# A change to a kernel

A Trainium2 kernel in raw Bass. Each change is traced through the code before it is run; then its result is given, and at the end why.

## The inputs

From the reference program:

~~~python
D_MODEL = 1024
BATCH = 1
SEQ = 256
DEPTH = 2
DEC_BATCH = 1
DEC_SEQ = 64
PAST_LEN = 256
CHUNK = 64
Q_BLOCK = 128
EPS = 1e-6
NEG_INF = -1e30
H_A = 4
DK_A = 32
DV_A = 64
GLA_RANK = 16
GLA_TAU = 16.0
H_D = 4
DK_D = 64
DV_D = 128
H_R = 4
DK_R = 64
DV_R = 64
ROPE_BASE = 10000.0
D_FF = 2816
W_GLA = H_A * DV_A
W_DIFF = H_D * DV_D
W_RET = H_R * DV_R
D_MIX = W_GLA + W_DIFF + W_RET
IN_SPLITS = (GLA_RANK, H_A * DK_A, H_A * DK_A, W_GLA, W_GLA,
             2 * H_D * DK_D, 2 * H_D * DK_D, W_DIFF,
             H_R * DK_R, H_R * DK_R, W_RET, W_RET)
D_IN = 3344
kernel_name = 'hymba_gla_diff_retention_macaron_step'
_drawn_inputs = setup_inputs
def setup_inputs(seed: int = 0) -> dict:
    key = jax.random.key(seed)
    ks = jax.random.split(key, 24)
    f32 = jnp.float32
    def nrm(k, shape, scale):
        return jax.random.normal(k, shape, f32) * scale
    def gain(k, shape):
        return 1.0 + 0.05 * jax.random.normal(k, shape, f32)
    return {
        'x_prompt': nrm(ks[0], (BATCH, SEQ, D_MODEL), 1.0),
        'x_sample': nrm(ks[1], (DEC_BATCH, DEC_SEQ, D_MODEL), 1.0),
        'cache_diff_k': nrm(ks[2], (DEPTH, DEC_BATCH, PAST_LEN, H_D, 2 * DK_D), 1.0),
        'cache_diff_v': nrm(ks[3], (DEPTH, DEC_BATCH, PAST_LEN, H_D, DV_D), 1.0),
        'state_gla': nrm(ks[4], (DEPTH, DEC_BATCH, H_A, DK_A, DV_A), 1.0),
        'state_ret': nrm(ks[5], (DEPTH, DEC_BATCH, H_R, DK_R, DV_R), 1.0),
        'ffn1_norm_pre': gain(ks[6], (DEPTH, D_MODEL)),
        'ffn1_w_up': nrm(ks[7], (DEPTH, D_MODEL, 2 * D_FF), D_MODEL ** -0.5),
        'ffn1_w_down': nrm(ks[8], (DEPTH, D_FF, D_MODEL), D_FF ** -0.5),
        'ffn1_norm_post': gain(ks[9], (DEPTH, D_MODEL)),
        'mix_norm_pre': gain(ks[10], (DEPTH, D_MODEL)),
        'w_in': nrm(ks[11], (DEPTH, D_MODEL, D_IN), D_MODEL ** -0.5),
        'w_gla_a2': nrm(ks[12], (DEPTH, GLA_RANK, H_A * DK_A), GLA_RANK ** -0.5),
        'b_gla_a': nrm(ks[13], (DEPTH, H_A * DK_A), 0.1),
        'gla_norm': gain(ks[14], (DEPTH, H_A, DV_A)),
        'diff_lambda': nrm(ks[15], (DEPTH, 4, DK_D), 0.1),
        'diff_subln': gain(ks[16], (DEPTH, DV_D)),
        'ret_norm': gain(ks[17], (DEPTH, H_R, DV_R)),
        'w_out': nrm(ks[18], (DEPTH, D_MIX, D_MODEL), D_MIX ** -0.5),
        'mix_norm_post': gain(ks[19], (DEPTH, D_MODEL)),
        'ffn2_norm_pre': gain(ks[20], (DEPTH, D_MODEL)),
        'ffn2_w_up': nrm(ks[21], (DEPTH, D_MODEL, 2 * D_FF), D_MODEL ** -0.5),
        'ffn2_w_down': nrm(ks[22], (DEPTH, D_FF, D_MODEL), D_FF ** -0.5),
        'ffn2_norm_post': gain(ks[23], (DEPTH, D_MODEL)),
    }
def setup_inputs(seed=0):
    import zlib
    import numpy as np
    out = dict(_drawn_inputs(seed))
    spreads = {}
    factors = {'diff_lambda': 3.473}
    for name, (base, spread) in spreads.items():
        noise = np.random.default_rng([zlib.crc32(name.encode()), seed]).standard_normal(out[name].shape)
        drawn = base * np.exp(spread * noise) if base else spread * noise
        out[name] = jnp.asarray(drawn.astype(out[name].dtype))
    for name, factor in factors.items():
        out[name] = (out[name] * factor).astype(out[name].dtype)
    return out
~~~

## The kernel

This version passes the check below. Parts that the changes do not touch are left out, as marked.

~~~python
from contextlib import ExitStack
import numpy as np
import concourse.bass as bass
from concourse import mybir
F32 = mybir.dt.float32
F32R = mybir.dt.float32r
U8 = mybir.dt.uint8
ACT = mybir.ActivationFunctionType
ALU = mybir.AluOpType
AX = mybir.AxisListType
P = 128
DEPTH, D, D_FF, D_IN = 2, 1024, 2816, 3344
T_P, T_S, PAST = 256, 64, 256
T = T_P + T_S
KD = D // P
KF = D_FF // P
TOK = (0, 128, 192)
EPS = 1e-6
RANK, H, DK_A, DV_A, DK_D, DV_D, DK_R, DV_R = 16, 4, 32, 64, 64, 128, 64, 64
# ... lines 20 to 25 left out
N_UP, N_DOWN, N_MIX, N_OUT = 2 * KF, 3 * KD, 27, KD
U_F1, U_MIX = 0, N_UP + N_DOWN
U_OUT = U_MIX + N_MIX
# ... lines 29 to 45 left out
LEVELS = (128, 64, 32, 16, 8, 4, 2, 1, 0)
SPLITS = DKK + DV + (GV, GV + 1, RV, RV + 1)
ATT = [(h, b) for h in range(H) for b in range(3)]
KEYS = (1, 2, 3)
BIAS_AT = (0, 128, 384)
OPENING = 4
PIECES = 8
G_BANK = tuple(v if v < OPENING + 2 else (v - OPENING - 2) % 3 for v in range(N_MIX))
G_PRIOR = tuple(max([w for w in range(v) if G_BANK[w] == G_BANK[v]], default=None) for v in range(N_MIX))
def tile_steps(v, *cuts):
    at = (0,) + cuts + (KD,)
# ... lines 57 to 67 stand in the diff
       ("part", 14, 5, 8)]
    + [("tok", 0), ("att_s", 0)] + P8[15][:1] + [("tok", 4)] + P8[15][1:]
    + [("att_s", 1), ("att_a", 0), ("ret_s", 1)] + P8[16]
    + [("ret_state",), ("att_t", 0), ("att_s", 2), ("att_a", 1)] + P8[17][:1] + [("att_o", 0), ("ret_o", 0)] + P8[17][1:]
    + [("att_t", 1), ("att_s", 3), ("att_a", 2), ("ret_o", 1)] + P8[18][:1] + [("att_o", 1), ("ret_mu", 0)] + P8[18][1:]
    + [("att_t", 2), ("att_s", 4), ("att_a", 3), ("ret_mu", 1)] + P8[19][:1] + [("att_o", 2), ("tok", 1)] + P8[19][1:]
    + [("att_t", 3), ("tok", 5), ("att_s", 5), ("att_a", 4)] + P8[20][:1] + [("att_o", 3)] + P8[20][1:]
# ... lines 75 to 84 stand in the diff
       ("out", 4), ("out", 5), ("out", 6), ("out", 7)]
)
def milestones():
    pe, act, dve, pool = [], [], [], []
    for kind, *arg in SCHEDULE:
        n = arg[0] if arg else None
        if kind == "past":
            pe.append(f"kct{n}")
            act.append(f"kct{n}")
        elif kind in ("tok", "ret_kt"):
# ... lines 95 to 119 left out
        elif kind in ("gla_state", "ret_state"):
            pe.append(kind)
            dve.append(kind)
        elif kind in ("gla_o", "rot", "ret_s", "ret_o"):
# ... lines 124 to 145 left out
        elif kind == "stat":
            pe.append(f"ms_{n}")
        elif kind == "root":
            act.append(f"sqrt_{n}")
            dve.append(f"inv_{n}")
        elif kind == "gates":
            act.append("gates")
        elif kind == "spread":
            pe.append(f"spread{n}")
            dve.append(f"head{n}")
# ... lines 156 to 163 stand in the diff
    def add(name, a):
        at[name] = (sum(x.shape[1] for x in parts), a.shape[1])
        parts.append(a.astype(np.float32))
    r = np.arange(P)
    add("ident", np.eye(P))
    add("ones", np.ones((P, 1)))
    add("eps", np.full((P, 1), EPS))
    lam = 0.8 - 0.6 * np.exp(-0.3 * np.arange(DEPTH))
    add("lam", np.tile(np.concatenate([lam, 1.0 - lam])[None, :], (P, 1)))
    add("mean64", np.kron(np.eye(2), np.ones((64, 64))) / 64.0)
    add("head128", np.ones((P, 1)) / 128.0)
    rot = np.zeros((P, P))
# ... lines 176 to 209 left out
    add("mean", mean.reshape(P, -1))
    add("fold", r[:, None] % T_S == np.arange(T_S)[None, :])
    add("pick", pick.reshape(P, -1))
    masks, half = [], r // 64
    for c in LEVELS[2:]:
# ... lines 215 to 221 stand in the diff
    with ctx:
        def sb(name, shape, dt=F32):
            return ctx.enter_context(nc.sbuf_tensor(name, shape, dt))
# ... lines 225 to 227 left out
        raw = [sb(f"raw{s}", [P, KD * P]) for s in range(SLOTS)]
        w_h = [sb(f"w_h{s}", [P, KD * P], F32R) for s in range(SLOTS)]
        w_l = [nc.alloc_sbuf_tensor_at(f"w_l{s}", [P, KD * P], F32R, offset=raw0 + s * 4 * KD * P) for s in range(SLOTS)]
        x = sb("x", [P, KD, T])
        y = sb("y", [P, KD, T])
        NCONST = sum(n for _, n in table_at.values())
        FIRST = table_at["rot"][0]
        N_PAR = 16 * 10
# ... lines 236 to 242 stand in the diff
        gains = [par[:, l, 0:6 * KD].rearrange("p (a k) -> p a k", a=6) for l in range(DEPTH)]
        smalls = [par[:, l, 6 * KD:PARAMS] for l in range(DEPTH)]
        rs = sb("rs", [P, T])
        var = sb("var", [P, 4])
        inv = sb("inv", [P, 4])
        ssum = sb("ssum", [P, T])
        ssum_x = sb("ssum_x", [P, T])
        sq_2 = sb("sq_2", [P, 2 * T])
# ... lines 251 to 288 left out
        scores = place("scores", [P, H, 4, P])
        probs = place("probs", [P, 2, 4 * P])
        near = probs[:, :, :].rearrange("p s c -> p (s c)")[:, 0:H * 3 * 64].rearrange("p (h c) -> p h c", h=H)
# ... lines 292 to 294 left out
        decay = place("decay", [P, T])
# ... lines 296 to 313 left out
        ps = ctx.enter_context(nc.psum_tensor("ps", [P, 8, 512], F32))
        ps_g, ps_m = ps[:, 0:4, :], ps[:, 4:8, :]
        ps_stat, ps_rs = ps[:, 6, :], ps[:, 7, :]
        x_out = const[:, table_at["cos"][0]:table_at["cos"][0] + 3 * D].rearrange("p (i c) -> p i c", i=3)
        def half(i, hf):
            return i, slice(hf * 512, hf * 512 + 512)
        def slot(l, u):
            return (l * UNITS + u) % SLOTS
# ... lines 322 to 328 left out
        masks_loaded = sem("masks_loaded")
# ... lines 330 to 333 left out
        x_new = sem("x_new")
        y_norm = sem("y_norm")
        xn_hi, xn_lo = sem("xn_hi"), sem("xn_lo")
# ... lines 337 to 356 left out
        mem_set = sem("scores_zeroed")
# ... lines 358 to 365 left out
        def after(e, l, who, name):
            e.wait_ge(mix[who], l * len(MILESTONES[who]) + place_of[who][name])
# ... lines 368 to 372 left out
        def _(sp):
# ... lines 374 to 392 left out
            sp.dma_start(x_in[:, 0:2, :], ins["x_prompt"][0].rearrange("(i p) c -> p i c", p=P)).then_inc(x_loaded, 16)
            sp.dma_start(x_in[0:64, 2, :], ins["x_prompt"][0, TOK[2]:T_P, :]).then_inc(x_loaded, 16)
            sp.dma_start(x_in[64:128, 2, :], ins["x_sample"][0]).then_inc(x_loaded, 16)
# ... lines 396 to 418 left out
        def hi(act, l, u, i=0):
            if u >= UNITS:
                l, u = l + 1, u - UNITS
            if l < DEPTH:
                s, cols = slot(l, u), blocks_of(u) * P
                act.wait_ge(raw_in[s], 16 * i + landed(l, u))
                act.activation(w_h[s][:, 0:cols], raw[s][:, 0:cols], ACT.Copy).then_inc(w_hi, 1)
        def lo(dve, l, u, i=0):
            if u >= UNITS:
                l, u = l + 1, u - UNITS
            if l < DEPTH:
                s, cols = slot(l, u), blocks_of(u) * P
                dve.wait_ge(w_hi, 6 * i + (l * UNITS + u + 1))
                dve.tensor_tensor(w_l[s][:, 0:cols], raw[s][:, 0:cols], w_h[s][:, 0:cols], ALU.subtract).then_inc(w_lo, 1)
        @block.gpsimd
        def _(pool):
            def add_y(l, m):
                for k in range(1, KD):
                    pool.wait_ge(y_norm, (l * 3 + m) * KD + k + 1)
                    pool.tensor_tensor(x[:, k, :], x[:, k, :], y[:, k, :], ALU.add).then_inc(x_new, 1)
            def sum_x(l, n):
                for k in range(5, KD):
                    pool.wait_ge(sq_x, (l * 3 + n) * KD + k + 1)
                    if k > 5:
                        pool.wait_ge(x_add, (l * 3 + n) * 2 + k - 5)
                    i = pool.tensor_tensor(ssum_x[:, :], y[:, 4, :] if k == 5 else ssum_x[:, :], y[:, k, :], ALU.add)
                    i.then_inc(x_add if k < KD - 1 else x_sum_hi, 1)
            def dist(l, n):
                c = LEVELS[n]
# ... lines 448 to 455 left out
            def qk(l, n):
# ... lines 457 to 461 left out
                mark("pool", pool.tensor_tensor(qk_w[n % 2][:, :, cols], z[:, GQ:GQ + 2, cols], w.broadcast_to([P, 2, w.shape[2]]),
                                                ALU.mult), f"qk{n}")
            for v in range(2):
                lo(pool, 0, v)
            for l in range(DEPTH):
                sum_x(l, 0)
                if l == 0:
                    for i in range(PIECES):
                        pool.wait_ge(w_used, SLOTS + 8 + 5 * i)
                        a, b = FIRST + i * (NCONST - FIRST) // PIECES, FIRST + (i + 1) * (NCONST - FIRST) // PIECES
# ... lines 472 to 478 stand in the diff
                               ).then_inc(past_in, 16)
                pool.dma_start(vc[:, :, :], ins["cache_diff_v"][bass.ds(l, 1), 0].rearrange("a (i p) h d -> p (a i) (h d)", p=P)
                               ).then_inc(past_in, 16)
                pool.dma_start(s0_a[:, :], ins["state_gla"][bass.ds(l, 1), 0].rearrange("a h d v -> (a h d) v")
                               ).then_inc(past_in, 16)
                pool.dma_start(s0_r[:, :, :], ins["state_ret"][bass.ds(l, 1), 0].rearrange("a (j h) d v -> (a h d) j v", j=2)
# ... lines 485 to 490 stand in the diff
                        dist(l, 0)
                        dist(l, 1)
# ... lines 493 to 500 stand in the diff
                            dist(l, n + 2)
                    elif kind == "gla_state":
# ... lines 503 to 507 left out
                    elif kind == "tok" and n == 7:
                        after(pool, l, "act", "tok7")
# ... lines 510 to 527 left out
            for hf in range(2):
                r, c = half(2, hf)
                pool.wait_ge(y_scaled, hf + 1)
                pool.tensor_tensor(x_out[:, r, c], x_out[:, r, c], x_in[:, r, c], ALU.add).then_inc(y_last, 1)
# ... lines 532 to 534 left out
        def _(pe):
# ... lines 536 to 541 left out
            def tile_part(s, bank, k0, k1, order=range(KD), xh=xn_h, xl=xn_l):
                for i in range(k0, k1):
                    k = order[i]
                    mm = product(ps[:, bank, 0:T], s, k, xh[:, k, :], xl[:, k, :], i == 0, i == KD - 1)
                if k1 == KD:
                    mm.then_inc(w_used, 1)
            def opening_step(l, u0, n, i, order=range(KD), xh=xn_h, xl=xn_l):
                pe.wait_ge(xn_lo, (l * 4 + n) * KD + i + 1)
                for t in range(OPENING):
                    if i == 0:
# ... lines 552 to 561 stand in the diff
            def stat_y(l, m):
                pe.wait_ge(y_acc, (l * 3 + m + 1) * (KD - 1) + 2)
                for i in range(3):
                    pe.matmul(ps_stat[:, i:i + 1], ssum[:, TOK[i]:TOK[i] + P], C("ones")[:, 0:1], start=i == 0, stop=False,
                              skip_group_check=True)
                pe.wait_ge(y_sq, (l * 3 + m + 1) * KD)
                for i in range(3):
                    mm = pe.matmul(ps_stat[:, i:i + 1], sq[1][:, TOK[i]:TOK[i] + P], C("ones")[:, 0:1], start=False, stop=True,
                                   skip_group_check=True)
                mm.then_inc(ss_mm, 1)
            def spread(l, m):
# ... lines 573 to 580 left out
            def ffn(l, u0, g0, norm, n, m):
                def up_pair(i, q, free):
                    pe.wait_ge(w_lo, 6 * i + (l * UNITS + u0 + 2 * q + 2))
# ... lines 584 to 628 left out
            for k in range(KD):
                if k >= 3:
                    pe.wait_ge(x_new, k - 2)
# ... lines 632 to 639 left out
            def heads_out(bank, j, sc, v_tok, s0, q0):
# ... lines 641 to 644 left out
                for h in pair:
                    pe.matmul(out(h)[:, 0:256], v(h, 0), s(h)[:, 256:512], start=True, stop=False, skip_group_check=True)
                for h in pair:
                    pe.matmul(out(h)[:, 128:256], v(h, 1), s(h)[:, 0:128], start=False, stop=False, skip_group_check=True)
                for h in pair:
                    pe.matmul(out(h)[:, 256:320], v(h, 2), s(h)[:, 192:256], start=False, stop=False, skip_group_check=True)
                for h in pair:
                    mm = pe.matmul(out(h)[:, 256:320], s0(h), q0(h), start=False, stop=True, skip_group_check=True)
                return mm
            def shared_free(l, kind, n=""):
                i = SHARED.index((kind, n))
                if i:
                    who, name = READER[SHARED[i - 1][0]]
                    after(pe, l, who, f"{name}{SHARED[i - 1][1]}")
                else:
                    pe.wait_ge(evac, l * GROUPS + G_MIX + OPENING)
            def mixer_step(l, kind, n):
                bank3 = ps[:, 3, :]
                if kind == "past":
                    pe.wait_ge(past_in, (l + 1) * 64)
                    pe.wait_ge(evac, l * GROUPS + G_MIX + OPENING + n + 1)
# ... lines 666 to 710 left out
                elif kind == "gla_state":
# ... lines 712 to 715 left out
                    mark("pe", pe.matmul(ps[:, 4, 256:512], gk_tok[64:128, 2, :], gv_tok[64:128, 2, :], start=True, stop=True,
                                         skip_group_check=True), "gla_state")
# ... lines 718 to 729 left out
                elif kind == "ret_s":
# ... lines 731 to 734 left out
                    for at, w, si, ti, st in ((256, 256, 0, 0, True), (0, 128, P, P, False), (128, 128, TOK[2], TOK[2], False)):
                        for hh, bank in ((0, 3), (1, 7)):
                            r = half_rows(hh)
                            mm = pe.matmul(ps[:, bank, at:at + w], k[r, si:si + P], q[r, ti:ti + w], start=st, stop=at == 128,
                                           skip_group_check=True)
# ... lines 740 to 746 left out
                elif kind == "ret_state":
# ... lines 748 to 750 left out
                    for j in range(2):
                        c = slice(j * P, (j + 1) * P)
                        for i in range(2):
                            pe.matmul(bank3[:, 2 * j * P:(2 * j + 1) * P], rk_tok[:, i, c], rv_tok[:, i, c], start=i == 0, stop=i == 1,
                                      skip_group_check=True)
# ... lines 756 to 767 left out
                elif kind == "att_s":
# ... lines 769 to 776 left out
                    else:
                        for at, w in ((0, PAST), (PAST, P)):
                            for m in range(2):
                                r = half_rows(m)
                                kk = z[r, DKK[h], TOK[2]:T] if at else kc_t[r, h, :]
                                mm = pe.matmul(ps[r, 4, at:at + w], z[r, DQ[h], T_P:T], kk, start=True, stop=True,
                                               skip_group_check=True)
# ... lines 784 to 794 left out
                elif kind == "att_o":
                    h, b = ATT[n]
                    after(pe, l, "act", f"att_t{n}")
                    if b == 0:
                        after(pe, l, "act", f"tok{4 + h}")
                        after(pe, l, *(("act", f"att_o{n - 1}") if h else ("dve", "ret_s1")))
                    for kt in range(KEYS[b]):
                        v = vc[:, kt, h * P:(h + 1) * P] if b == 2 and kt < 2 else dv_tok[:, kt, h, :]
                        o, w = (slice(b * P, (b + 1) * P), P) if b < 2 else (slice(T_P, T), T_S)
                        mm = pe.matmul(ps[:, 7, o], v, probs_t[:, kt, 0:w], start=b == 0, stop=kt == b, skip_group_check=True)
# ... lines 805 to 813 stand in the diff
                            mm = pe.matmul(bank3[0:44, 0:T], C("mean")[:, 44 * q:44 * q + 44], z[:, q, :], start=q == rows[0],
                                           stop=q == rows[-1])
                    else:
                        for i in range(3):
                            mm = pe.matmul(ps[:, STAT_BANK[n], T + i:T + i + 1], z[:, STAT_OF[n], TOK[i]:TOK[i] + P], C("head128"), start=True, stop=True,
                                           skip_group_check=True)
                    mark("pe", mm, f"ms_{n}")
                elif kind == "spread":
# ... lines 822 to 827 left out
                    else:
                        for i in range(3):
                            mm = pe.matmul(ps[:, bank, TOK[i]:TOK[i] + P], inv_h[:, n - 4, i:i + 1].broadcast_to([P, P]), C("ident"),
                                           start=True, stop=True)
                    mark("pe", mm, f"spread{n}")
# ... lines 833 to 839 stand in the diff
                opening(l, U_MIX, 1, 1)
                pe.wait_ge(tables_loaded, PIECES * 16)
                pe.wait_ge(pick_loaded, 16)
                for kind, *arg in SCHEDULE:
                    if kind == "part":
                        v, k0, k1 = arg
                        if k0 == 0:
                            pe.wait_ge(w_lo, l * UNITS + U_MIX + v + 1)
# ... lines 848 to 852 left out
                for v in range(OPENING, N_OUT):
                    pe.wait_ge(w_lo, l * UNITS + U_OUT + v + 1)
# ... lines 855 to 862 left out
        def _(act):
            act.dma_start(const[:, 0:FIRST], ins["tables"][:, 0:FIRST]).then_inc(x_loaded, 16)
            norms = ("ffn1_norm_pre", "ffn1_norm_post", "mix_norm_pre", "mix_norm_post", "ffn2_norm_pre", "ffn2_norm_post")
            for n, name in enumerate(norms):
                r = n * DEPTH * KD
                act.dma_start(par_in[r:r + DEPTH * KD, :], ins[name].rearrange("l (k p) -> (l k) p", p=P)).then_inc(par_loaded, 16)
            act.dma_start(par_in[ROW_B:ROW_B + DEPTH, :], ins["b_gla_a"]).then_inc(par_loaded, 16)
            act.dma_start(par_in[ROW_GLA:ROW_GLA + 2 * DEPTH, :], ins["gla_norm"].rearrange("l (j h) v -> (l j) (h v)", j=2)
                          ).then_inc(par_loaded, 16)
            act.dma_start(par_in[ROW_ATT:ROW_ATT + DEPTH, :], ins["diff_subln"]).then_inc(par_loaded, 16)
            act.dma_start(par_in[ROW_RET:ROW_RET + 2 * DEPTH, :], ins["ret_norm"].rearrange("l (j h) v -> (l j) (h v)", j=2)
                          ).then_inc(par_loaded, 16)
            act.dma_start(a2[:, :, :], ins["w_gla_a2"].rearrange("l r c -> r l c")).then_inc(lam_loaded, 16)
# ... lines 876 to 884 left out
            def root_x(l, m):
                act.wait_ge(x_stat, l * 3 + m + 1)
                act.activation(sq[0][:, :], ps_stat[:, 0:T], ACT.Sqrt, scale=1.0 / D).then_inc(x_root, 1)
            def root_y(l, m, half):
                act.wait_ge(ss_mm, l * 3 + m + 1)
                act.activation(var[:, 0:3], ps_stat[:, 0:3], ACT.Sqrt, scale=(4.0 if half else 1.0) / D).then_inc(ss_sqrt, 1)
            def pre(l, n, norm, m, u0):
                def square(k):
                    act.activation(y[:, k, :], x[:, k, :], ACT.Square).then_inc(sq_x, 1)
                for k in range(KD):
                    act.wait_ge(x_new, (l * 3 + m) * KD + k + 1)
# ... lines 896 to 962 left out
            def mixer_step(l, kind, n):
# ... lines 964 to 969 left out
                elif kind == "tok":
                    dst = dk_tok[:, :, n, :] if n < 4 else dv_tok[:, :, n - 4, :] if n < 8 else \
                        (gv_tok if n < 10 else rv_tok)[:, :, n % 2 * P:(n % 2 + 1) * P]
                    after(act, l, "pe", f"tok{n}")
                    mark("act", act.activation(dst, rows3, ACT.Copy), f"tok{n}")
                elif kind == "logit":
                    after(act, l, "pe", "logit")
                    mark("act", act.activation(wgt[0][:, :], ps[:, 7, 0:T], ACT.Abs, bias=smalls[l][:, C_BIAS:C_BIAS + 1]), "abs")
                    act.drain()
# ... lines 979 to 984 stand in the diff
                    after(act, l, "pool", f"dist{n}")
                    act.activation(w[:, :, 0:c], w[:, :, 0:c], ACT.Exp, scale=-1.0 / 16)
                    mark("act", act.activation(w[:, :, c:2 * c], w[:, :, c:2 * c], ACT.Exp, scale=1.0 / 16), f"weight{n}")
                elif kind == "level":
                    if n == 8:
                        after(act, l, "dve", "score8")
                        from_near = near.rearrange("p h (b c) -> p h b c", c=64)
                        for b in (0, 2):
                            act.activation(scores[0:64, :, b, 0:64], from_near[0:64, :, b, :], ACT.Copy)
                        mark("act", act.activation(scores[64:P, :, 0:3, 64:P], from_near[64:P, :, :, :], ACT.Copy), "placed")
                elif kind == "gla_keys":
# ... lines 996 to 999 left out
                    act.drain()
# ... lines 1001 to 1030 left out
                elif kind == "squares":
                    act.drain()
# ... lines 1033 to 1040 left out
                elif kind == "root":
                    dst, src = (root_a, bank3[0:44, 0:T]) if n == "a" else (var_h[:, STAT_OF[n] - 4, :], ps[:, STAT_BANK[n], T:T + 3])
                    after(act, l, "pe", f"ms_{n}")
                    mark("act", act.activation(dst, src, ACT.Sqrt, bias=C("eps")[0:44 if n == "a" else P, :]), f"sqrt_{n}")
                elif kind == "gates":
                    act.wait_ge(evac, l * GROUPS + G_MIX + N_MIX)
                    mark("act", act.activation(z[:, GR:GR + 4, :], z[:, GR:GR + 4, :], ACT.Silu), "gates")
                elif kind == "spread":
# ... lines 1049 to 1055 stand in the diff
            for l in range(DEPTH):
                ffn(l, U_F1, 0, 0)
                if l == 0:
# ... lines 1059 to 1074 stand in the diff
                        hi(act, l, U_F2 + 3)
                root_y(l, 1, False)
                act.wait_ge(kv_stored, (l + 1) * 64)
# ... lines 1078 to 1080 left out
            for hf in range(2):
                r, c = half(2, hf)
# ... lines 1083 to 1090 left out
        def _(dve):
            dve.sem_inc(y_acc, 2)
            for k in range(KD):
# ... lines 1094 to 1103 left out
                dve.tensor_copy(x[:, k, :], ps[:, X_IN_BANK[k % 3], 0:T]).then_inc(x_new, 1)
            dve.drain()
            def lambda_sums():
# ... lines 1107 to 1112 left out
                dve.drain()
                dve.tensor_reduce(lam_e[:, :], lam_p[:, :, :], axis=AX.X, op=ALU.add).then_inc(lam_s, 1)
            def lambda_final():
# ... lines 1116 to 1119 left out
                dve.drain()
                for l in range(DEPTH):
                    dve.tensor_tensor(smalls[l][:, C_LAM:C_LAM + 1], smalls[l][:, C_LAM:C_LAM + 1], C("lam")[:, l:l + 1], ALU.add)
                dve.drain()
# ... lines 1124 to 1126 left out
                dve.drain()
            def tile(t, k):
                return t[:, k, :] if isinstance(k, int) else t[:, bass.ds(k, 1), :].rearrange("p a t -> p (a t)")
            def split_lo(l, n, k, src, gain, at):
# ... lines 1131 to 1136 left out
                i.then_inc(xn_lo, 1)
# ... lines 1138 to 1141 left out
            def add_first(k):
                dve.tensor_tensor(y[:, k, :], y[:, k, :], ps_rs[:, 0:T], ALU.mult).then_inc(y_norm, 1)
            def post(l, n, norm, update):
                if update:
                    add_first(0)
                    dve.drain()
                    dve.tensor_tensor(x[:, 0, :], x[:, 0, :], y[:, 0, :], ALU.add).then_inc(x_new, 1)
                    add_first(1)
                    add_first(2)
                for k in range(KD):
                    if norm is not None:
                        split_lo(l, n, k, x, norm, k)
                    if l == 0 and n == 0 and k == 0:
                        dve.wait_ge(w_lo, 2)
                        lo(dve, l, 2)
                        lo(dve, l, 3)
                    if update and k + 3 < KD:
                        add_first(k + 3)
            def sum_x(l, m):
                dve.wait_ge(sq_x, (l * 3 + m) * KD + 4)
                dve.scalar_tensor_tensor(ssum[:, :], y[:, 0, :], D * EPS / P, y[:, 1, :], ALU.add, ALU.add)
                dve.drain()
                dve.tensor_tensor(ssum[:, :], ssum[:, :], y[:, 2, :], ALU.add)
                dve.drain()
                dve.tensor_tensor(ssum[:, :], ssum[:, :], y[:, 3, :], ALU.add)
                dve.drain()
                dve.wait_ge(x_sum_hi, l * 3 + m + 1)
                dve.tensor_tensor(ssum[:, :], ssum[:, :], ssum_x[:, :], ALU.add).then_inc(x_sum, 1)
            def root_x(l, m):
                dve.wait_ge(x_root, l * 3 + m + 1)
                dve.reciprocal(rs[:, :], sq[0][:, :])
                dve.drain()
# ... lines 1174 to 1183 left out
            def add_square(l, m, phase, b):
                dve.drain()
                dve.wait_ge(y_sq, l * 3 * KD + (m + (phase * KD + 1)))
                dve.tensor_tensor(ssum[:, :], ssum[:, :], sq[b][:, :], ALU.add).then_inc(y_acc, 1)
            def ffn(l, u0, g0, norm):
                f, phase = norm // 4, norm // 2
                def up_step(i, q, ahead, late):
                    v = 3 * i + q
                    dve.wait_ge(w_used, 6 * i + (SLOTS + l * UNITS + u0 + 2 * q + 2))
# ... lines 1193 to 1196 left out
                    dve.drain()
# ... lines 1198 to 1209 left out
                for v in range(KF - 4, KF):
# ... lines 1211 to 1215 left out
                    dve.drain()
# ... lines 1217 to 1240 left out
            def rows_out(l, m):
                dve.wait_ge(ss_sqrt, l * 3 + m + 1)
                dve.reciprocal(inv[:, 0:3], var[:, 0:3]).then_inc(inv_out, 1)
                dve.drain()
                dve.wait_ge(x_turned, 6)
                for hf in range(2):
                    dve.wait_ge(y_turn, hf + 1)
                    for i in range(2):
                        r, c = half(i, hf)
                        dve.scalar_tensor_tensor(x_out[:, r, c], ps[:, Y_BANK[2 * i + hf], :], inv[:, i:i + 1], x_out[:, r, c],
                                                 ALU.mult, ALU.add).then_inc(y_rows, 1)
            def mixer_step(l, kind, n):
# ... lines 1253 to 1257 left out
                elif kind == "decay":
                    dve.drain()
                    after(dve, l, "act", "softplus")
                    dve.tensor_tensor(qk_w[0][:, 1, :], qk_w[0][:, 0, :], wgt[0][:, :], ALU.subtract)
                    dve.drain()
# ... lines 1263 to 1267 left out
                elif kind == "level":
                    if n == 0:
                        dve.wait_ge(mem_set, l + 1)
                        then_pass(dve)
                        after(dve, l, "pe", "level0")
                        i = dve.tensor_copy(scores[:, :, 3, :], ps_m[:, :, 3 * P:4 * P])
                    elif n == 1:
                        dve.drain()
                        after(dve, l, "pe", "level1")
                        then_pass(dve)
                        for at in (0, 2):
                            i = dve.tensor_copy(scores[0:64, :, at, 64:P], ps_m[0:64, :, 64 * at:64 * at + 64])
                    else:
# ... lines 1281 to 1287 stand in the diff
                    mark("dve", dve.tensor_tensor(q_s[:, :], q_s[:, :], z[:, GQ, T_P:T], ALU.mult), "q_start")
                    after(dve, l, "act", "to_end")
                    after(dve, l, "pe", "level6")
                    mark("dve", dve.tensor_tensor(qk_w[0][:, 1, :], z[:, GK, :], wgt[0][:, :], ALU.mult), "k_end")
                elif kind == "gla_state":
                    after(dve, l, "pe", "gla_state")
                    dve.wait_ge(past_in, (l + 1) * 64)
                    for h in range(H):
# ... lines 1296 to 1303 left out
                elif kind == "att_s":
# ... lines 1305 to 1315 left out
                    dve.drain()
                    mark("dve", dve.tensor_reduce(tiny[:, 8 + 2 * s:8 + 2 * s + maps], pr, axis=AX.X, op=ALU.max, negate=True),
                         f"att_max{n}")
                elif kind == "att_a":
# ... lines 1320 to 1326 left out
                    dve.drain()
                    if b < 2:
                        p1 = probs[:, s, keys:2 * keys]
                        dve.tensor_scalar(p1, p1, inv_p[:, 1:2], smalls[l][:, C_LAM:C_LAM + 1], ALU.mult, ALU.mult)
                        dve.drain()
# ... lines 1332 to 1335 left out
                elif kind == "rot":
                    zt, t = z[:, RQ + n, :], y[:, 7, :]
                    after(dve, l, "pe", f"rot{n}")
                    dve.drain()
                    dve.tensor_tensor(t, ps[:, ROT_BANK[n], 0:T], C("sin"), ALU.mult)
                    dve.tensor_tensor(zt, zt, C("cos"), ALU.mult)
                    dve.drain()
                    mark("dve", dve.tensor_tensor(zt, zt, t, ALU.add), f"rot{n}")
                elif kind == "ret_dec":
                    dve.drain()
# ... lines 1346 to 1370 left out
                elif kind == "ret_mu":
                    dve.drain()
                    after(dve, l, "pe", f"ret_mu{n}")
                    mark("dve", dve.tensor_tensor(y[:, 6 + n, :], y[:, 6 + n, :], bank3[:, 0:T], ALU.subtract), f"ret_xc{n}")
                elif kind == "root":
                    after(dve, l, "act", f"sqrt_{n}")
                    if n == "a":
                        dve.reciprocal(inv_a, root_a)
                        dve.drain()
                        dve.tensor_copy(inv_2[0:44, :], inv_a)
                        dve.drain()
# ... lines 1382 to 1385 left out
                elif kind == "spread":
# ... lines 1387 to 1392 left out
                    if n in (0, 1, 6, 7):
                        dve.drain()
# ... lines 1395 to 1402 left out
            for l in range(DEPTH):
# ... lines 1404 to 1406 left out
                if l == 0:
                    dve.wait_ge(masks_loaded, 16)
                    then_pass(dve)
                    dve.wait_ge(tables_loaded, PIECES * 16)
                def z_tile(v):
                    src = ps[:, G_BANK[v], 0:T]
                    scale = DK_A ** -0.5 if v - 1 == GQ else 0.125 if v - 1 in DQ + (RK, RK + 1) else None
                    dve.wait_ge(w_used, SLOTS + l * UNITS + U_MIX + v + 1)
# ... lines 1415 to 1420 left out
                for v in range(OPENING):
                    z_tile(v)
                for v in (6, 7):
                    lo(dve, l, U_MIX + v)
                for kind, *arg in SCHEDULE:
                    if kind == "part":
# ... lines 1427 to 1435 stand in the diff
                        add_square(l, v, 1, v % 2)
                    if v < 5:
                        lo(dve, l, U_OUT + 6 + v)
                    if v == N_OUT - 2:
                        lo(dve, l, U_F2 + 3)
# ... lines 1441 to 1457 left out
def kernel(**inputs):
# ... lines 1459 to 1463 left out
    tables, table_at, masks = constants()
    arrays, ins, outs = {}, {}, {}
    for name in _INS + ["tables", "masks"]:
        a = _np.ascontiguousarray(tables if name == "tables" else masks if name == "masks" else inputs[name])
        arrays[f"in_{name}_dram"] = a
        ins[name] = nc.dram_tensor(f"in_{name}_dram", a.shape, _mybir.dt.from_np(a.dtype), kind="ExternalInput").ap()
    for name, shape in _OUTS.items():
        outs[name] = nc.dram_tensor(f"out_{name}_dram", shape, F32, kind="ExternalOutput").ap()
# ... lines 1472 to 1474 left out
~~~

## The check

Each version is built for the chip and then run in the instruction-level simulator with its race detector on. The run must end, and the outputs must be finite and agree with the reference within bounds. A version can fail by a data race, a semaphore race, a deadlock, NaN or inf, wrong values, a read of memory that it has not written, or a refusal by the build. The simulator fills memory that was never written with NaN and refuses most reads of bytes that still belong to an earlier tile.

## Change 1, to the kernel above

~~~diff
--- before.py
+++ after.py
@@ -57,11 +57,11 @@
     return [("part", v, a, b) for a, b in zip(at, at[1:])]
 P8 = {v: tile_steps(v, 4) for v in range(OPENING, N_MIX)}
 SCHEDULE = (
-    tile_steps(4) + [("logit",)] + tile_steps(5) + [("decay",)] + tile_steps(6) + [("past", 0), ("past", 1), ("tok", 8), ("rot", 0), ("weight", 0)]
-    + P8[7][:1] + [("tok", 9), ("rot", 1), ("weight", 1)] + P8[7][1:]
-    + [("part", 8, 0, 5), ("weight", 2), ("level", 0), ("part", 8, 5, 8), ("part", 9, 0, 2), ("weight", 3), ("level", 1),
-       ("part", 9, 2, 7), ("rot", 2), ("weight", 4), ("level", 2), ("part", 9, 7, 8), ("part", 10, 0, 4), ("rot", 3), ("weight", 5),
-       ("level", 3), ("part", 10, 4, 8), ("part", 11, 0, 1), ("tok", 10), ("weight", 6), ("level", 4), ("part", 11, 1, 6),
+    P8[4][:1] + [("logit",)] + P8[4][1:] + P8[5][:1] + [("decay",)] + P8[5][1:] + tile_steps(6) + [("past", 0), ("past", 1), ("rot", 0), ("weight", 0)]
+    + P8[7][:1] + [("rot", 1), ("weight", 1)] + P8[7][1:]
+    + [("part", 8, 0, 5), ("weight", 2), ("level", 0), ("tok", 8), ("part", 8, 5, 8), ("part", 9, 0, 2), ("weight", 3), ("level", 1),
+       ("tok", 9), ("part", 9, 2, 7), ("weight", 4), ("level", 2), ("rot", 2), ("part", 9, 7, 8), ("part", 10, 0, 4), ("weight", 5),
+       ("level", 3), ("rot", 3), ("part", 10, 4, 8), ("part", 11, 0, 1), ("weight", 6), ("level", 4), ("part", 11, 1, 6), ("tok", 10),
        ("weight", 7), ("level", 5), ("part", 11, 6, 8), ("part", 12, 0, 3), ("gla_keys",), ("tok", 11), ("level", 6),
        ("part", 12, 3, 8), ("level", 7), ("ketok",), ("part", 13, 0, 5), ("level", 8), ("ret_dec",), ("part", 13, 5, 8),
        ("gla_state",), ("ret_kt", 0), ("part", 14, 0, 2), ("gla_o", 0), ("gla_o", 1), ("ret_kt", 1), ("part", 14, 2, 5), ("ret_s", 0),
@@ -75,10 +75,10 @@
     + [("att_t", 4), ("att_s", 6), ("att_a", 5)] + P8[21][:1] + [("att_o", 4), ("tok", 2)] + P8[21][1:]
     + [("att_t", 5), ("att_s", 7), ("att_a", 6)] + P8[22][:1] + [("att_o", 5), ("tok", 6)] + P8[22][1:]
     + [("att_t", 6), ("att_s", 8), ("att_a", 7)] + P8[23][:1] + [("att_o", 6), ("tok", 3), ("squares", "a")] + P8[23][1:]
-    + [("att_t", 7), ("att_s", 9), ("att_a", 8)] + P8[24][:1] + [("att_o", 7), ("tok", 7)] + P8[24][1:]
-    + [("stat", "a"), ("att_t", 8), ("att_s", 10), ("att_a", 9), ("root", "a")] + P8[25][:1] + [("att_o", 8)] + P8[25][1:]
+    + [("att_t", 7), ("att_s", 9), ("att_a", 8), ("stat", "a"), ("root", "a")] + P8[24][:1] + [("att_o", 7), ("tok", 7)] + P8[24][1:]
+    + [("att_t", 8), ("att_s", 10), ("att_a", 9)] + P8[25][:1] + [("att_o", 8), ("squares", "b")] + P8[25][1:]
     + [("att_t", 9), ("att_s", 11), ("att_a", 10)] + P8[26][:1]
-    + [("att_o", 9), ("squares", "b"), ("att_a", 11), ("spread", 2), ("spread", 3), ("lo", 2), ("lo", 3)] + P8[26][1:]
+    + [("att_o", 9), ("spread", 2), ("spread", 3), ("att_a", 11), ("lo", 2), ("lo", 3)] + P8[26][1:]
     + [("att_t", 10), ("stat", "b"), ("att_o", 10), ("att_t", 11), ("root", "b"), ("out", 0), ("att_o", 11), ("squares", "c"),
        ("spread", 4), ("stat", "c"), ("root", "c"), ("lo", 4), ("gates",), ("out", 1), ("spread", 5), ("spread", 0), ("lo", 5),
        ("out", 2), ("lo", 0), ("spread", 1), ("spread", 6), ("lo", 1), ("out", 3), ("spread", 7), ("lo", 6), ("lo", 7), ("ahead",),
@@ -156,8 +156,9 @@
     return {"pe": pe, "act": act, "dve": dve, "pool": pool}
 MILESTONES = milestones()
 READER = {"tok": ("act", "tok"), "rot": ("dve", "rot"), "ret_kt": ("act", "ret_kt"), "ketok": ("act", "ketok"), "ret_s": ("dve", "ret_s"),
-          "ret_state": ("dve", "ret_state"), "ret_o": ("dve", "ret_o"), "ret_mu": ("dve", "ret_xc")}
-SHARED = [(kind, "" if not arg else arg[0]) for kind, *arg in SCHEDULE if kind in READER and (kind, *arg) not in (("rot", 0), ("rot", 1))]
+          "ret_state": ("dve", "ret_state"), "ret_o": ("dve", "ret_o"), "ret_mu": ("dve", "ret_xc"), "stat": ("act", "sqrt_")}
+SHARED = [(kind, "" if not arg else arg[0]) for kind, *arg in SCHEDULE
+          if kind in READER and (kind, *arg) not in (("rot", 0), ("rot", 1), ("stat", "b"), ("stat", "c"))]
 ROT_BANK = (6, 7, 3, 3)
 def constants():
     parts, at = [], {}
@@ -215,7 +216,8 @@
         t = 64 * half[:, None] + np.arange(64)[None, :]
         s = r[:, None]
         m = (s // (2 * c) == t // (2 * c)) & (s % (2 * c) < c) & (t % (2 * c) >= c) if c else s == t
-        masks.append(np.concatenate([m, m & (half[:, None] == 1), m], axis=1))
+        m = np.concatenate([m, m & (half[:, None] == 1), m], axis=1)
+        masks.append(m.reshape(P, -1, 2, c)[:, :, 1, :].reshape(P, -1) if c else m)
     return np.concatenate(parts, axis=1), at, np.concatenate(masks, axis=1).astype(np.uint8)
 def build(nc, ins, outs, table_at):
     ctx = ExitStack()
@@ -236,7 +238,7 @@
         NCONST -= 8 * P
         const = sb("const", [P, NCONST])
         pick = sb("pick", [P, 8, P], F32R)
-        mask = sb("mask", [P, 7, 3 * 64], U8)
+        mask = sb("mask", [P, (6 + 2) * 96], U8)
         par = sb("par", [P, DEPTH, PARAMS])
         a2 = sb("a2", [RANK, DEPTH, P])
         lam_e = sb("lam_e", [P, DEPTH * 2])
@@ -472,7 +474,7 @@
                         pool.dma_start(const[:, a:b], ins["tables"][:, a:b]).then_inc(tables_loaded, 16)
                     pool.dma_start(pick[0:44, :, :].rearrange("p a b -> p (a b)"), ins["tables"][0:44, NCONST:]).then_inc(pick_loaded, 16)
                     pool.wait_ge(w_used, SLOTS + 8 + 5 * PIECES)
-                    pool.dma_start(mask[:, :, :].rearrange("p a b -> p (a b)"), ins["masks"]).then_inc(masks_loaded, 16)
+                    pool.dma_start(mask[:, :], ins["masks"]).then_inc(masks_loaded, 16)
                 pool.wait_ge(w_used, SLOTS + l * UNITS + U_MIX)
                 then_pass(pool)
                 pool.dma_start(kc_raw, ins["cache_diff_k"][bass.ds(l, 1), 0].rearrange("a (i p) h d -> p (a i) (h d)", p=P)
@@ -485,6 +487,7 @@
                                ).then_inc(past_in, 16)
                 add_y(l, 0)
                 sum_x(l, 1)
+                pool.memset(near[:, :, :], 0.0)
                 for kind, *arg in SCHEDULE:
                     n = arg[0] if arg else None
                     if kind == "decay":
@@ -493,8 +496,9 @@
                     elif kind == "past" and n == 1:
                         after(pool, l, "pe", "kct1")
                         then_pass(pool)
-                        pool.memset(near[:, :, :], 0.0)
-                        pool.memset(scores[:, :, :, :], 0.0).then_inc(mem_set, 1)
+                        for b, t in ((0, 0), (1, 64), (2, 0)):
+                            i = pool.memset(scores[:, :, b, t:t + 64], 0.0)
+                        i.then_inc(mem_set, 1)
                     elif kind == "weight":
                         qk(l, n)
                         if n < 6:
@@ -552,10 +556,15 @@
                         pe.wait_ge(w_lo, l * UNITS + u0 + t + 1)
                     tile_part(slot(l, u0 + t), t, i, i + 1, order, xh, xl)
             def opening(l, u0, n, m):
-                for i in range(KD):
+                for i in range(KD // 2):
                     opening_step(l, u0, n, i)
-                    if i == KD - 2:
+                for t in range(OPENING):
+                    if t == OPENING - 1:
                         stat_x(l, m)
+                    for i in range(KD // 2, KD):
+                        if t == 0:
+                            pe.wait_ge(xn_lo, (l * 4 + n) * KD + i + 1)
+                        tile_part(slot(l, u0 + t), t, i, i + 1)
             def stat_x(l, m):
                 pe.wait_ge(x_sum, l * 3 + m + 1)
                 pe.matmul(ps_stat[:, 0:T], C("ones").broadcast_to([P, P]), ssum[:, :], start=True, stop=True).then_inc(x_stat, 1)
@@ -805,9 +814,12 @@
                     mark("pe", mm, f"att_o{n}")
                 elif kind == "stat":
                     after(pe, l, "act", f"squares_{n}")
-                    after(pe, l, "act", {"a": "tok7", "b": "sqrt_a", "c": "att_t11"}[n])
-                    if n == "b":
+                    if n == "a":
+                        shared_free(l, kind, n)
+                    elif n == "b":
                         after(pe, l, "dve", "head2")
+                    else:
+                        after(pe, l, "act", "att_t11")
                     if n == "a":
                         rows = list(ROW_AT)
                         for q in rows:
@@ -833,7 +845,7 @@
                 elif kind == "out":
                     if n == 0:
                         pe.wait_ge(evac, l * GROUPS + G_MIX + N_MIX)
-                        after(pe, l, "act", "sqrt_a")
+                        after(pe, l, "act", "tok7")
                     opening_step(l, U_OUT, 2, n, HEAD_ORDER, xw_h, xw_l)
             for l in range(DEPTH):
                 ffn(l, U_F1, G_F1, 0, 0, 0)
@@ -979,6 +991,8 @@
                     act.activation(wgt[0][:, :], wgt[0][:, :], ACT.Exp, scale=-1.0)
                     act.drain()
                     mark("act", act.activation(wgt[0][:, :], wgt[0][:, :], ACT.Ln, bias=1.0), "softplus")
+                    hi(act, l, U_MIX + 8)
+                    act.preload_act_table(ACT.Exp)
                 elif kind == "weight":
                     c = LEVELS[n]
                     w = wgt[n % 2][:, 0:T_P if c >= 64 else T].rearrange("p (b c) -> p b c", c=2 * c)
@@ -1049,7 +1063,8 @@
                     after(act, l, "dve", f"head{n}")
                     split_hi(l, 2, n, y, None)
                 elif kind == "ahead":
-                    hi(act, l, U_OUT + 5)
+                    for v in (4, 5):
+                        hi(act, l, U_OUT + v)
             for v in range(2):
                 hi(act, 0, v)
             act.wait_ge(params, 1)
@@ -1059,16 +1074,19 @@
                     act.wait_ge(lam_s, 1)
                     act.activation(lam_e[:, :], lam_e[:, :], ACT.Exp).then_inc(lam_s, 1)
                 pre(l, 1, 2, 1, U_MIX)
-                for v in range(6, 9):
+                act.preload_act_table(ACT.Exp)
+                for v in (6, 7):
                     hi(act, l, U_MIX + v)
                 for kind, *arg in SCHEDULE:
                     if kind == "part":
-                        if arg[2] == KD:
+                        if arg[2] == KD and arg[0] + 5 < N_MIX + OPENING:
                             hi(act, l, U_MIX + arg[0] + 5)
                     else:
                         mixer_step(l, kind, arg[0] if arg else None)
                 for v in range(N_OUT):
                     y_tile(l, v, None, 1, v % 6, v % 2, 3, SLOTS + l * UNITS + U_OUT + v + 1)
+                    if v == 0:
+                        act.preload_act_table(ACT.Sqrt)
                     if v < 5:
                         hi(act, l, U_OUT + 6 + v)
                     if v == N_OUT - 2:
@@ -1281,7 +1299,14 @@
                         dve.drain()
                         after(dve, l, "pe", f"level{n}")
                         then_pass(dve)
-                        i = dve.copy_predicated(near, mask[:, n - 2:n - 1, :].broadcast_to([P, H, 3 * 64]), ps_m[:, :, 0:3 * 64])
+                        c = LEVELS[n]
+                        if c:
+                            pairs = lambda t: t.rearrange("p h (g a c) -> p h g a c", a=2, c=c)[:, :, :, 1, :]
+                            m = mask[:, (n - 2) * 96:(n - 1) * 96].rearrange("p (o g c) -> p o g c", o=1, c=c)
+                            i = dve.copy_predicated(pairs(near), m.broadcast_to([P, H, 96 // c, c]), pairs(ps_m[:, :, 0:3 * 64]))
+                        else:
+                            m = mask[:, 6 * 96:8 * 96].rearrange("p (o t) -> p o t", o=1)
+                            i = dve.copy_predicated(near, m.broadcast_to([P, H, 3 * 64]), ps_m[:, :, 0:3 * 64])
                     mark("dve", i, f"score{n}")
                 elif kind == "gla_keys":
                     after(dve, l, "act", "from_start")
@@ -1427,9 +1452,12 @@
                         v, k0, k1 = arg
                         if k1 == KD:
                             z_tile(v)
-                            lo(dve, l, U_MIX + v + 4)
+                            if v != 6:
+                                lo(dve, l, U_MIX + v + 4)
                     else:
                         mixer_step(l, kind, arg[0] if arg else None)
+                        if kind == "rot" and arg[0] == 1:
+                            lo(dve, l, U_MIX + 10)
                 dve.memset(ssum[:, :], D * EPS / P)
                 for v in range(N_OUT):
                     if v < KD - 1:
~~~

### Trace

1. Hunks in order.
- a. SCHEDULE head: `logit` and `decay` move inside tiles 4 and 5; `tok` 8, 9, 10 and `rot` 2, 3 move later.
- b. SCHEDULE tail: `stat a`, `root a` move before `tok 7`; `squares b` earlier; `spread 2`, `spread 3` before `att_a 11`.
- c. `READER` gains `stat`; `SHARED` gains `("stat","a")` (bank 3).
- d. Masks keep the upper half of each 2c group; `mask` becomes `[P, 768]` U8, with its DMA.
- e. Pool: `near` memset moves behind `sum_x(l, 1)`; `scores` memset becomes three 64-column strips; `mem_set`.
- f. PE `opening` reordered (banks 0 to 3, `xn_lo`, `w_used`, `x_stat`).
- g. PE `stat` and `out 0` waits.
- h. ACT: `hi` order (`w_hi`), three `preload_act_table` calls.
- i. DVE: `copy_predicated` on pairs; `lo(U_MIX+10)` moves behind `rot 1` (`w_lo`).

2. Hunk a, `logit`. `P8[4][:1]` is `("part",4,0,4)`, so `logit` now precedes the end of tile 4. DVE runs `z_tile(v)` for v = 0..3 before the schedule and for tile 4 only at `k1 == KD`. From `v - 1 == GQ`, tile v fills `z[:, v-1]`; v = 0 is the first tile. Does `logit` need tile 4? The PE lines of `logit` and the DVE wait are left out (666 to 710). ACT reads bank 7 behind `after(act, l, "pe", "logit")`; tile 4 uses `G_BANK[4]` = 4 and tile 5 bank 5, so no tile part lands in bank 7.

3. Hunk h, `w_hi` counts. `lo(u)` waits `w_hi >= l*UNITS+u+1`, so `hi` must run once per unit in order. New order relative to `U_MIX`: 6, 7, then 8 at `logit` (before tile 4 ends), then v+5 = 9 at v = 4, up to v = 25, which gives 30 (`30 < 27+4`). v = 26 gives 31 and is skipped. `U_OUT = U_MIX+27`, so 31 and 32 are `U_OUT+4`, `+5`, issued at `ahead`; 33 on follow in the `N_OUT` loop. Each unit appears once, ascending.

4. `lo` order on DVE: 6, 7, then 8 (v = 4), 9 (v = 5), none at v = 6, 10 after `rot 1`, 11 at the end of tile 7, up to 30 at v = 26. `rot 1` sits between `P8[7][:1]` and `P8[7][1:]`, so the order is ascending. Cycle? `lo(8)` needs `hi(8)`, issued after `softplus`, which needs only PE `logit`. `rot 1` on DVE needs PE `rot1`, behind tile 7's first part, which waits `w_lo` for unit 7, long raised. Tile 10 is the first to need `lo(10)`. The `lo` calls for units 31 and 32 are left out (1395 to 1402); `hi(31)` now comes later, at `ahead`. PE needs it only at `for v in range(OPENING, N_OUT)`, after the schedule. `("lo", n)` entries carry head numbers 0 to 7, not units.

5. Hunk f. Steps i = 0..3 run as before; then t = 0 runs i = 4..7 with `xn_lo` waits up to `+8`, t = 1, 2 follow, `stat_x`, then t = 3. `start` is `i == 0` in each bank t, `w_used` rises at `k1 == KD` in order t = 0, 1, 2, 3: four increments, same order. `stat_x` writes bank 6, outside 0 to 3. The second half uses default `order`, `xh`, `xl`, as `opening_step(l, u0, n, i)` did. The earlier `w_used` lets DVE read bank 0 while PE writes bank 3, which is a different bank.

6. Hunks b, c, g: bank 3. The shared chain now reads `tok 3`, `stat a`, `tok 7`. `stat a` calls `shared_free`, waiting on ACT `tok3`; `tok 7` waits `READER["stat"]` = ACT `sqrt_` + `a` = `sqrt_a`, a name that `milestones()` appends at `root`. ACT reaches `root a` before `tok 7`, and PE marks `ms_a` before it: no cycle. `out 0` writes banks 0 to 3 and now waits ACT `tok7`, the last bank 3 reader; `tok7` lies behind PE `tok7`, behind `sqrt_a`. `stat b` loses `sqrt_a`, which the same chain supplies, since PE `tok 7` precedes `stat b`. `squares a` precedes `stat a` in the schedule; `squares b` follows `att_o 8`. Its body is left out. `spread 2`, `3` follow DVE `root a`.

7. Hunks d, i. For n = 2..7, c = 32, 16, 8, 4, 2, 1. Each mask of 192 columns reshapes to `(g, 2, c)` with g = 96/c = 3, 6, 12, 24, 48, 96, and index 1 keeps 96 columns; the dropped half has `t % (2c) < c`, where the mask is false. Total 6·96 + 192 = 768 = `(6+2)*96`. Slices: n = 2 gives 0:96, n = 7 gives 480:576, n = 8 gives 576:768. `pairs(near)` is `[P, 4, g, c]`, equal to the broadcast mask and the PSUM view. One PSUM input; all inputs start at partition 0. Free dims h, g, c are three. `mask` shrinks from 1344 to 768 bytes.

8. Hunk e, coverage of `scores`. Strips: block 0 columns 0:64, block 1 columns 64:128, block 2 columns 0:64. Other writers by the name `scores`: level 0 fills block 3; level 1 fills `[0:64, :, at, 64:P]` for blocks 0, 2; ACT fills `[0:64, :, b, 0:64]` for 0, 2 and `[64:P, :, 0:3, 64:P]`. Blocks 0 and 2 are whole. None of these writes block 1 columns 0:64. Is that read? `heads_out` reads `s(h)` in a 512-column layout: 256:512, 0:128, 192:256. If `s` is the plain view, 128:192 is never read, and 0:128, 192:256, 256:512 are all written. The definition of `s` is left out.

9. Ordering of the strips. `mem_set` sits on the third memset only. The Trainium skill, GPSIMD Engine Reference, states that each core works through its own 16 partitions instruction after instruction, and that completion needs all eight cores. All three strips span all partitions with the same partition-to-core map and are disjoint. DVE writes at levels 0, 1 touch none of the strips. ACT overwrites parts of the strips at `placed`, behind `score8`, behind `dve.wait_ge(mem_set, l + 1)`. The `near` memset had no increment of its own in either version and still precedes the increment.

10. The moved `near` memset. It now runs with no mixer wait, behind `sum_x(l, 1)`, whose last wait is `sq_x >= (3l+1)*8+8`, raised by ACT in `pre(l, 1, ...)`. `near` is a view of `probs`, allocated by `place`. Earlier users: layer l-1 attention and whatever shares the region during `ffn`. ACT reaches `pre` after its own `ffn`, and `x_new` from `add_y(l, 0)` depends on the finished down projection, so FFN readers are done. Does the region alias something live between `pre` and `kct1`? The old wait on `kct1` points to `kc_raw`, loaded by the pool DMA earlier and read by PE at `past`. The strips keep that wait; `near` drops it. Whether `probs` overlaps `kc_raw`, `vc` or the `xn` buffers is decided in left-out lines between 251 and 313. The printed lines show `scores` and `probs` as separate placements.

11. `preload_act_table` takes no memory operand. The Trainium skill does not say how the builder treats it. Neighbours are `hi` and `y_tile`, with no semaphore count altered. Moved `tok` 8, 9, 10 and `rot` 2, 3 keep their bank 3 order through `SHARED`, and their source tiles finish earlier relative to them than before.

12. Weighing. Counts of `w_hi`, `w_lo`, `w_used` and the bank 3 chain close, and the mask shapes agree. No fault is certain. Possible ones: a race of the early `near` memset with an aliased buffer, then `logit` or `decay` needing a later tile. The riskiest new access is `pool.memset(near[:, :, :], 0.0)`, closed from before by `pool.wait_ge(sq_x, ...)` in `sum_x` and from after by `dve.wait_ge(mem_set, l + 1)`. The forecast is a pass.

Verdict before the run: it passes the check (chance of passing: 62 in 100).

### Result

The version passed the check. It also gave the right result on a Trainium2 chip.

## Why change 1 passed

A near version failed with a data race:

~~~text
RaceCondition: Serialization hazard (Pool instruction with Q7 core 4 writing SBUF partitions 64-79 then Pool instruction with Q7 core 0 writing SBUF partitions 64-79): the earlier instruction is Pool instruction #36 and engine Pool is only synchronized with Pool instructions through #33 when the current instruction issues; two Q7 cores both reading, or both writing, the same 16 SBUF partitions at the same time can corrupt data and hang the Pool engine (seen on trn2 hardware). Make the Pool engine wait for the earlier instruction's completion before it issues the current one.
Earlier instruction:
[cut]
~~~

From that version to this one (the hunks that bear on the fault; 4 others are left out):

~~~diff
--- before.py
+++ after.py
@@ -497,6 +497,6 @@
                         after(pool, l, "pe", "kct1")
                         then_pass(pool)
-                        for b in (0, 2):
-                            i = pool.memset(scores[64:P, :, b, 0:64], 0.0)
+                        for b, t in ((0, 0), (1, 64), (2, 0)):
+                            i = pool.memset(scores[:, :, b, t:t + 64], 0.0)
                         i.then_inc(mem_set, 1)
                     elif kind == "weight":
@@ -657,5 +657,5 @@
                     pe.matmul(out(h)[:, 128:256], v(h, 1), s(h)[:, 0:128], start=False, stop=False, skip_group_check=True)
                 for h in pair:
-                    pe.matmul(out(h)[:, 256:320], v(h, 2)[64:P, :], s(h)[64:P, 192:256], start=False, stop=False, skip_group_check=True)
+                    pe.matmul(out(h)[:, 256:320], v(h, 2), s(h)[:, 192:256], start=False, stop=False, skip_group_check=True)
                 for h in pair:
                     mm = pe.matmul(out(h)[:, 256:320], s0(h), q0(h), start=False, stop=True, skip_group_check=True)
~~~

The most fragile place is the new zeroing on the Pool queue, `pool.memset(scores[:, :, b, t:t + 64], 0.0)`. No printed wait orders it behind the last Pool instructions before it, the `near` memset and the `dist` writes: `after(pool, l, "pe", "kct1")` waits on PE, and the body of `then_pass` is not printed. The slice `[:` keeps it right. The operand starts at partition 0, so core 4 serves partitions 64-79, the same core as in the earlier write that the message names.

The deciding rule comes from the message: Q7 cores are counted from the operand's start partition, and two cores must not write the same 16 partitions at once. The Trainium skill, GPSIMD Engine Reference, adds that consecutive Pool instructions are no barrier between cores.

The near version zeroed `scores[64:P, :, b, 0:64]`. Starting at 64, core 0 wrote partitions 64-79 while core 4 of instruction #36 could still be writing them, since Pool was synchronized only through #33. The message is cut; #36 is likely a write of `dist` from the `decay` step. The calls of `dist` stand in the passing kernel too, though its body is not printed; by the message #36 starts at partition 0, as the strips now do. The hazard is real on trn2.

If `s` (not printed) is the plain view of `scores`, the strip `(1, 64)` supplies the zeros in partitions 0:64 for the full-height read `s(h)[:, 192:256]`, which the near version limited to `64:P`.

The trace in hindsight. Step 9 decided it: the strips "span all partitions with the same partition-to-core map". It compared the strips only with each other; by the message the earlier Pool writes matter too, and disjoint bytes do not close this hazard. Step 12 named the `near` memset as riskiest, while the near version failed at the strips.

Step 10 is false in "whose last wait is `sq_x >= (3l+1)*8+8`": at k = 7 the wait `x_add >= (3l+1)*2+2` follows it.

Steps 2, 4, 6, 8, 10 and 11 rested on left-out lines or builder behaviour. The result settles their doubts for this version: `logit` inside tile 4, the columns 0:64 of block 1, aliasing of `near`, and `preload_act_table`.

To carry over. When a change adds or narrows a Pool compute instruction, compare its start partition with that of the Pool instructions just before it. If the starts differ and the partitions overlap, different Q7 cores touch the same 16 partitions, and where both read or both write them, a wait that covers the earlier instruction's completion or an explicit drain is needed even for disjoint bytes.
